# A change to a kernel

A Trainium2 kernel in Tile. Each change is traced through the code before it is run; then its result is given, and at the end why.

## The inputs

From the reference program:

~~~python
D_MODEL = 1024
BATCH = 1
SEQ = 512
DEPTH = 1
HEAD_DIM = 64
ROPE_DIM = HEAD_DIM // 4
ROPE_THETA = 500000.0
DIFF_HEADS = 4
DIFF_V_DIM = 2 * HEAD_DIM
NSA_HEADS = 8
NSA_KV_HEADS = 2
NSA_GROUP = NSA_HEADS // NSA_KV_HEADS
N_BRANCH = 3
CMP_BLOCK = 32
CMP_STRIDE = 16
CMP_HIDDEN = 4 * HEAD_DIM
SEL_BLOCK = 64
SEL_TOP_N = 16
WINDOW = 512
D_FF = 2816
Q_BLOCK = 128
SEL_Q_CHUNK = 64
MIX_WIDTH = DIFF_HEADS * DIFF_V_DIM + NSA_HEADS * HEAD_DIM
IN_SIZES = (DIFF_HEADS * 2 * HEAD_DIM, DIFF_HEADS * 2 * HEAD_DIM, DIFF_HEADS * DIFF_V_DIM,
            NSA_HEADS * HEAD_DIM) + (NSA_KV_HEADS * HEAD_DIM,) * 6 + (NSA_HEADS * N_BRANCH,)
IN_WIDTH = sum(IN_SIZES)
EPS = 1e-6
NEG_INF = -1e30
FORCE_SCORE = 1e9
kernel_name = "hymba_diffattn_nsa_macaron_layer"
_drawn_inputs = setup_inputs
def setup_inputs(seed: int = 0) -> dict:
    key = jax.random.key(seed)
    ks = jax.random.split(key, 26)
    f32 = jnp.float32
    L = DEPTH
    def w(k, shape, fan_in):
        return jax.random.normal(k, shape, f32) * fan_in ** -0.5
    def gain(k, n):
        return 1.0 + 0.1 * jax.random.normal(k, (L, n), f32)
    return {
        'x': jax.random.normal(ks[0], (BATCH, SEQ, D_MODEL), f32),
        'ff1_norm_pre': gain(ks[1], D_MODEL),
        'ff1_w_gate': w(ks[2], (L, D_MODEL, D_FF), D_MODEL),
        'ff1_w_up': w(ks[3], (L, D_MODEL, D_FF), D_MODEL),
        'ff1_w_down': w(ks[4], (L, D_FF, D_MODEL), D_FF),
        'ff1_norm_post': gain(ks[5], D_MODEL),
        'mix_norm_pre': gain(ks[6], D_MODEL),
        'w_in': w(ks[7], (L, D_MODEL, IN_WIDTH), D_MODEL),
        'lambda_q1': 0.1 * jax.random.normal(ks[8], (L, HEAD_DIM), f32),
        'lambda_k1': 0.1 * jax.random.normal(ks[9], (L, HEAD_DIM), f32),
        'lambda_q2': 0.1 * jax.random.normal(ks[10], (L, HEAD_DIM), f32),
        'lambda_k2': 0.1 * jax.random.normal(ks[11], (L, HEAD_DIM), f32),
        'diff_subln': gain(ks[12], DIFF_V_DIM),
        'cmp_pe_k': 0.1 * jax.random.normal(ks[13], (L, CMP_BLOCK, HEAD_DIM), f32),
        'cmp_k_w1': w(ks[14], (L, CMP_BLOCK * HEAD_DIM, CMP_HIDDEN), CMP_BLOCK * HEAD_DIM),
        'cmp_k_w2': w(ks[15], (L, CMP_HIDDEN, HEAD_DIM), CMP_HIDDEN),
        'cmp_pe_v': 0.1 * jax.random.normal(ks[16], (L, CMP_BLOCK, HEAD_DIM), f32),
        'cmp_v_w1': w(ks[17], (L, CMP_BLOCK * HEAD_DIM, CMP_HIDDEN), CMP_BLOCK * HEAD_DIM),
        'cmp_v_w2': w(ks[18], (L, CMP_HIDDEN, HEAD_DIM), CMP_HIDDEN),
        'w_out': w(ks[19], (L, MIX_WIDTH, D_MODEL), MIX_WIDTH),
        'mix_norm_post': gain(ks[20], D_MODEL),
        'ff2_norm_pre': gain(ks[21], D_MODEL),
        'ff2_w_gate': w(ks[22], (L, D_MODEL, D_FF), D_MODEL),
        'ff2_w_up': w(ks[23], (L, D_MODEL, D_FF), D_MODEL),
        'ff2_w_down': w(ks[24], (L, D_FF, D_MODEL), D_FF),
        'ff2_norm_post': gain(ks[25], D_MODEL),
    }
def setup_inputs(seed=0):
    import zlib
    import numpy as np
    out = dict(_drawn_inputs(seed))
    spreads = {}
    factors = {'lambda_k1': 8.0, 'lambda_q2': 8.0, 'cmp_pe_k': 8.0}
    for name, (base, spread) in spreads.items():
        noise = np.random.default_rng([zlib.crc32(name.encode()), seed]).standard_normal(out[name].shape)
        drawn = base * np.exp(spread * noise) if base else spread * noise
        out[name] = jnp.asarray(drawn.astype(out[name].dtype))
    for name, factor in factors.items():
        out[name] = (out[name] * factor).astype(out[name].dtype)
    return out
~~~

## The kernel

This version passes the check below. Parts that the changes do not touch are left out, as marked.

~~~python
import math
from contextlib import ExitStack
import concourse.bass as bass
import concourse.tile as tile
from concourse import mybir
from concourse.masks import make_identity
from concourse._compat import with_exitstack
F32 = mybir.dt.float32
F32R = mybir.dt.float32r
BF16 = mybir.dt.bfloat16
AF = mybir.ActivationFunctionType
ALU = mybir.AluOpType
AX = mybir.AxisListType
P = 128
D = 1024
S = 512
KT = D // P
NT = S // P
# ... lines 19 to 21 left out
DH = 64
NH = 8
NG = 2
HG = 4
DIFF_H = 4
NCB = 31
CHID = 256
# ... lines 29 to 33 left out
RING = 6
class Stream:
    def __init__(self, nc, raw, ring, ahead):
        self.nc, self.raw, self.ring, self.ahead = nc, raw, ring, ahead
        self.specs, self.made, self.taken = [], [], 0
    def add(self, src, a, b, pool=None, tag="ring", bufs=RING):
        self.specs.append((src, a, b, pool, tag, bufs))
    def _make(self):
        nc = self.nc
        i = len(self.made)
        src, a, b, pool, tag, bufs = self.specs[i]
        n = a * b
        raw = self.raw.tile([P, 1024], F32, name=f"raw{i}", tag="raw", bufs=4)
        rv = raw[:, :n].rearrange("p (a b) -> p a b", a=a)
        nc.sync.dma_start(rv, src)
        t = (pool or self.ring).tile([P, 2, 1024], F32R, name=f"wp{i}", tag=tag, bufs=bufs)
        nc.scalar.copy(t[:, 0, :n], raw[:, :n])
        nc.vector.tensor_sub(t[:, 1, :n], raw[:, :n], t.bitcast(F32)[:, 0, :n])
        self.made.append(tuple(t[:, j, :n].rearrange("p (a b) -> p a b", a=a) for j in range(2)))
    def prefetch(self, n):
        while len(self.made) < min(len(self.specs), n):
            self._make()
    def next(self):
        self.prefetch(self.taken + self.ahead)
        w = self.made[self.taken]
        self.made[self.taken] = None
        self.taken += 1
        return w
@with_exitstack
def layer(ctx: ExitStack, tc: tile.TileContext, io, out):
    nc = tc.nc
    cst = ctx.enter_context(tc.tile_pool(name="cst", bufs=1))
    sb = ctx.enter_context(tc.tile_pool(name="sb", bufs=1))
    ident = cst.tile([P, P], F32, name="ident")
    make_identity(nc, ident)
    identb = cst.tile([P, P], BF16, name="identb")
    nc.vector.tensor_copy(identb, ident)
# ... lines 71 to 77 stand in the diff
        return sb.tile(shape, dtype, name=name, tag="S", bufs=14)
    def small(name, shape, dtype=F32):
# ... lines 80 to 86 stand in the diff
    ws = Stream(nc, sb, sb, RING - 1)
    def add_ffn(f):
        for c in range(NF):
            for w in ("gate", "up"):
                ws.add(io[f"{f}_w_{w}"][0, :, c * P:(c + 1) * P].rearrange("(k p) f -> p k f", p=P), KT, P)
        for c in range(NF):
            ws.add(io[f"{f}_w_down"][0, c * P:(c + 1) * P, :].rearrange("p (a b) -> p a b", a=2), 2, 512)
    def add_in(c0, n):
        for j in range(4):
            ws.add(io["w_in"][0, 256 * j:256 * (j + 1), c0:c0 + n].rearrange("(k p) f -> p k f", p=P), 2, n)
    add_ffn("ff1")
    add_in(2048, 512)
    add_in(2560, 280)
    for w in "kv":
        for j in range(4):
            ws.add(io[f"cmp_{w}_w1"][0, 512 * j:512 * (j + 1), :].rearrange("(k p) f -> p k f", p=P), 4, CHID)
# ... lines 103 to 109 stand in the diff
        w = ss.shape[-1]
        ms = small("ms", [P, w])
        nc.vector.tensor_scalar(ms, ss, second if second is not None else 0.0, n * EPS, op0=ALU.add, op1=ALU.add)
        r = small("r", [P, w])
        nc.gpsimd.tensor_tensor(r, ms, mhalf[:, :w], op=ALU.pow)
        return r
    def split(hi, lo, src):
        nc.scalar.copy(hi, src)
        nc.vector.tensor_sub(lo, src, hi.bitcast(F32))
    def new_xT(name):
        return [[slot8(f"{name}{p}{j}") for j in range(2)] for p in "hl"]
    def prenorm(t, g, xT, bank):
        x = x_res[t]
        junk = slot2("junk", [P, D], BF16)
        ss = small("ss", [P, 1])
        nc.scalar.activation(junk, x, AF.Square, accum_out=ss)
# ... lines 126 to 137 stand in the diff
        for j in range(2):
            junk = slot2("junk", [P, 512], BF16)
            nc.scalar.activation(junk, y[j], AF.Square, accum_out=ss[:, j:j + 1])
        r = rstd(ss[:, 0:1], D, ss[:, 1:2])
        for j in range(2):
            sl = slice(j * 512, (j + 1) * 512)
            tmp = slot2("tmp", [P, 512])
            nc.vector.scalar_tensor_tensor(tmp, y[j], r, g[:, sl], op0=ALU.mult, op1=ALU.mult)
            nc.vector.tensor_add(x[:, sl], x[:, sl], tmp)
    def mm3(ps, a, b, start, stop):
# ... lines 148 to 154 stand in the diff
        def chunk(c, wg, wu, t0, t1):
            n = t1 - t0
            ps = []
            for w in (wg, wu):
                p = bank("gu")[:, :n]
                for k in range(KT):
                    mm3(p, (w[0][:, k, :], w[1][:, k, :]),
                        tuple(xT[s][k // 4][:, k % 4, t0:t1] for s in range(2)), k == 0, k == KT - 1)
                ps.append(p)
            sg = slot2("sg", [P, 512])
# ... lines 165 to 173 stand in the diff
        def split_h(c):
            hh, hl = slot2("hh", [P, S], F32R), slot2("hl", [P, S], F32R)
            split(hh, hl, hv(c))
            return hh, hl
        def down(c, t, a, w):
            sl = slice(t * P, (t + 1) * P)
            for s, r in ((0, 0), (0, 1), (1, 0)):
                for j in range(2):
                    nc.tensor.matmul(y[t][j], a[s][:, sl], w[r][:, j, :], start=c == 0 and s + r == 0,
                                     stop=c == NF - 1 and s == 1)
        for c in range(NF - TAIL):
            a, w = split_h(c), ws.next()
            for t in range(NT):
                down(c, t, a, w)
        aw = [(split_h(c), ws.next()) for c in range(NF - TAIL, NF)]
        for t in range(NT):
            for c in range(TAIL):
                down(NF - TAIL + c, t, *aw[c])
            after(t, y[t])
    for t in range(NT):
        x = sb.tile([P, D], F32, name=f"x{t}", tag="x", bufs=4)
        nc.sync.dma_start(x, io["x"][0, t * P:(t + 1) * P, :])
        x_res.append(x)
        if t == 0:
            g1 = gain("ff1_norm_pre", math.sqrt(D))
            ws.prefetch(2)
    trig = cst.tile([P, NT, 4, 8], F32, name="trig")
    cmask = cst.tile([P, NT, 33], F32, name="cmask")
    dmask = cst.tile([P, P], F32, name="dmask")
    with tc.tile_pool(name="ps1", bufs=1, space=bass.MemoryType.PSUM, reuse_waits="tile") as ps1:
# ... lines 204 to 233 stand in the diff
    nc.vector.tensor_copy(cmb, cmask[:, :, None, :32].to_broadcast([P, NT, HG, 32]))
    lamt = slot2("lamt", [P, 4, DH])
    for j, n in enumerate(("lambda_q1", "lambda_k1", "lambda_q2", "lambda_k2")):
        nc.sync.dma_start(lamt[:, j, :], bass.AP(tensor=io[n].tensor, offset=io[n].offset, ap=[[0, P], [1, DH]]))
    lp = slot2("lp", [P, 2, DH])
    nc.vector.tensor_mul(lp, lamt[:, 0::2, :], lamt[:, 1::2, :])
    ls = cst.tile([P, 2], F32, name="ls")
    nc.vector.tensor_reduce(ls, lp, axis=AX.X, op=ALU.add)
    le = cst.tile([P, 2], F32, name="le")
    nc.scalar.activation(le, ls, AF.Exp)
    nlam = cst.tile([P, 1], F32, name="nlam")
    nc.vector.tensor_sub(nlam, le[:, 1:2], le[:, 0:1])
    nc.vector.tensor_scalar(nlam, nlam, 1.0, -LAMBDA_INIT, op0=ALU.mult, op1=ALU.add)
    gsub = cst.tile([P, 2 * DH], F32, name="gsub")
# ... lines 248 to 273 stand in the diff
            nc.tensor.transpose(ps[:, j * P:(j + 1) * P], dup[:, j0 + j].rearrange("p a b -> p (a b)"), ident)
        return ps[:, :n * P].rearrange("p (n q) -> p n q", n=n)
    def stacked(dst, ps):
        nc.scalar.copy(dst, ps)
        nc.vector.tensor_sub(dst[DH:], ps[DH:], dst.bitcast(F32)[DH:])
    kT = [slot4(f"kT{b}", [P, NG, S], F32R) for b in range(2)]
    vN = [[slot2(f"v{b}{p}", [P, NT, P], F32R) for p in "hl"] for b in range(2)]
    kc2 = slot4("kc2", [P, 4, 256])
# ... lines 282 to 340 stand in the diff
        u = slot2("gu", [M, CHID])
        nc.vector.tensor_mul(u, pre, pre)
        nc.vector.tensor_scalar(u, u, 0.044715, 1.0, op0=ALU.mult, op1=ALU.add)
# ... lines 344 to 349 stand in the diff
        hT = [slot2(f"hT{p}", [P, 2, M], F32R) for p in "hl"]
# ... lines 351 to 380 stand in the diff
        nc.tensor.matmul(ps[:, :L], q[:, 0, h, :], k[:, :L], start=True, stop=False)
        nc.tensor.matmul(ps[:, :L], q[:, 1, h, :], k[:, :L], start=False, stop=False)
        nc.tensor.matmul(ps[:, L - P:L], identb, dmb, start=False, stop=True)
        return ps[:, :L]
    def exps(ps, i, total):
        L = (i + 1) * P
        nm = small("nm", [P, 1])
        nc.vector.tensor_reduce(nm, ps, axis=AX.X, op=ALU.max, negate=True)
        p = slot2("p", [P, S])
# ... lines 390 to 408 stand in the diff
            nc.vector.tensor_reduce(l, pc, axis=AX.X, op=ALU.add)
            cf = small("cf", [P, HG])
# ... lines 411 to 495 stand in the diff
        nc.vector.tensor_reduce(ss, sq, axis=AX.X, op=ALU.add)
# ... lines 497 to 530 stand in the diff
            return ps2.tile([P, 512], F32, name=name, tag="b", bufs=8)
        def after2(t, y):
            if t == 0:
# ... lines 534 to 540 stand in the diff
        "ff2_w_down", "ff2_norm_post"]
def _constants(np):
    f = np.float32
    inv = f(500000.0) ** (-np.arange(0, 16, 2, dtype=f) / f(16))
    ang = np.arange(S, dtype=f)[:, None] * inv[None, :]
    cos, sin = np.cos(ang), np.sin(ang)
    trig = np.stack([cos, sin, cos * f(0.125), sin * f(0.125)], axis=1).astype(f)
    t = np.arange(S)[:, None]
    c = np.arange(32)[None, :]
    valid = (16 * c + 31 <= t) & (c < NCB)
# ... lines 551 to 554 left out
def kernel(**inputs):
# ... lines 556 to 561 left out
    io = {n: nc.dram_tensor(n, a.shape, F32, kind="ExternalInput").ap() for n, a in arrays.items()}
    out = nc.dram_tensor("out", (1, S, D), F32, kind="ExternalOutput").ap()
    with tile.TileContext(nc) as tc:
        layer(tc, io, out)
    r = run_bass_kernel_spmd(nc, [arrays], core_ids=[0])
    return r.results[0]["out"]
~~~

## The check

Each version is built for the chip and then run in the instruction-level simulator with its race detector on. The run must end, and the outputs must be finite and agree with the reference within bounds. A version can fail by a data race, a semaphore race, a deadlock, NaN or inf, wrong values, a read of memory that it has not written, or a refusal by the build. The simulator fills memory that was never written with NaN and refuses most reads of bytes that still belong to an earlier tile. Tile gives a tile its slot at its first write; tiles of one tag take their slots in the order in which the code first writes them, while other ready work may be reordered; a deadlock over slots is found when the kernel is built. The race detector takes semaphore waits and drains, with what follows from them, as order. Queue order serves between TensorE's matmuls and transposes, except in the row-tile case below; on another engine it does not order a compute instruction's write after an earlier compute instruction's read, whatever the distance. It also counts as data races, when nothing orders them, two engines on one PSUM bank and 32-partition quadrant, reads included; two matmuls from different row tiles of one tiling mode into one bank and quadrant; and two Pool instructions in which different Q7 cores both read or both write the same 16 partitions, the cores being counted from each operand's start partition. A wait on an engine's compute instruction covers its earlier compute instructions. Most reads of SBUF or PSUM bytes last written under another tensor's name are refused, padding included.

## Change 1, to the kernel above

~~~diff
--- before.py
+++ after.py
@@ -71,7 +71,7 @@
     mhalf = cst.tile([P, 4], F32, name="mhalf")
     nc.vector.memset(mhalf, -0.5)
     def slot8(name, dtype=F32R):
-        return sb.tile([P, 4, 512], dtype, name=name, tag="A", bufs=10)
+        return sb.tile([P, 4, 512], dtype, name=name, tag="A", bufs=11)
     def slot4(name, shape, dtype=F32):
         return sb.tile(shape, dtype, name=name, tag="M", bufs=5)
     def slot2(name, shape, dtype=F32):
@@ -80,7 +80,7 @@
         return sb.tile(shape, dtype, name=name, tag="sm", bufs=24)
     x_res = []
     def gain(name, factor):
-        g = sb.tile([P, D], F32, name=name + "_g", tag="g", bufs=2)
+        g = slot4(name + "_g", [P, D])
         nc.sync.dma_start(g, bass.AP(tensor=io[name].tensor, offset=io[name].offset, ap=[[0, P], [1, D]]))
         nc.vector.tensor_scalar(g, g, factor, None, op0=ALU.mult)
         return g
@@ -103,7 +103,7 @@
     for c0 in (1536, 512, 1024, 0):
         add_in(c0, 512)
     for k in (4, 5, 6, 7, 0, 1, 2, 3):
-        tag = {} if k not in (2, 3) else dict(tag="A", bufs=10)
+        tag = {} if k not in (2, 3) else dict(tag="A", bufs=11)
         ws.add(io["w_out"][0, k * P:(k + 1) * P, :].rearrange("p (a b) -> p a b", a=2), 2, 512, **tag)
     add_ffn("ff2")
     def rstd(ss, n, second=None):
@@ -126,12 +126,14 @@
         r = rstd(ss, D)
         xn = slot4("xn", [P, D])
         nc.vector.scalar_tensor_tensor(xn, x, r, g, op0=ALU.mult, op1=ALU.mult)
-        for j in range(2):
-            ps = bank(f"xt{j}")
-            for k in range(4):
-                nc.tensor.transpose(ps[:, k * P:(k + 1) * P], xn[:, (4 * j + k) * P:(4 * j + k + 1) * P], ident)
-            sl = slice(t * P, (t + 1) * P)
-            split(xT[0][j][:, :, sl], xT[1][j][:, :, sl], ps.rearrange("p (k q) -> p k q", k=4))
+        def transposes():
+            for j in range(2):
+                ps = bank(f"xt{j}")
+                for k in range(4):
+                    nc.tensor.transpose(ps[:, k * P:(k + 1) * P], xn[:, (4 * j + k) * P:(4 * j + k + 1) * P], ident)
+                sl = slice(t * P, (t + 1) * P)
+                split(xT[0][j][:, :, sl], xT[1][j][:, :, sl], ps.rearrange("p (k q) -> p k q", k=4))
+        return transposes
     def postnorm(t, y, g):
         x = x_res[t]
         ss = small("ss2", [P, 2])
@@ -148,7 +150,7 @@
         nc.tensor.matmul(ps, a[0], b[0], start=start, stop=False)
         nc.tensor.matmul(ps, a[0], b[1], start=False, stop=False)
         nc.tensor.matmul(ps, a[1], b[0], start=False, stop=stop)
-    def ffn(f, xT, bank, after):
+    def ffn(f, xT, bank, between, after):
         h = [slot8(f"{f}h{j}", F32) for j in range((NF + 3) // 4)]
         def hv(c):
             return h[c // 4][:, c % 4, :]
@@ -165,9 +167,10 @@
             nc.scalar.activation(sg[:, :n], ps[0], AF.Silu)
             nc.vector.tensor_mul(hv(c)[:, t0:t1], sg[:, :n], ps[1])
         w = [(ws.next(), ws.next()) for _ in range(HEAD)]
-        for t0 in (0, S // 2):
+        for j in range(2):
+            between(j)
             for c in range(HEAD):
-                chunk(c, *w[c], t0, t0 + S // 2)
+                chunk(c, *w[c], j * S // 2, (j + 1) * S // 2)
         for c in range(HEAD, NF):
             chunk(c, ws.next(), ws.next(), 0, S)
         y = [[bank("y") for _ in range(2)] for _ in range(NT)]
@@ -204,30 +207,38 @@
         def bank1(name):
             return ps1.tile([P, 512], F32, name=name, tag="b", bufs=8)
         xT = new_xT("xa")
-        for t in range(NT):
-            prenorm(t, g1, xT, bank1)
+        todo = [prenorm(t, g1, xT, bank1) for t in range(NT)]
+        def between(j):
+            for f in todo[2 * j:2 * j + 2]:
+                f()
         xTm = []
+        turn = []
         def after1(t, y):
             if t == 0:
                 xTm.append(new_xT("xb"))
                 after1.g = (gain("ff1_norm_post", 0.5 * math.sqrt(D)), gain("mix_norm_pre", math.sqrt(D)))
             postnorm(t, y, after1.g[0])
-            prenorm(t, after1.g[1], xTm[0], bank1)
-        ffn("ff1", xT, bank1, after1)
+            turn.append(prenorm(t, after1.g[1], xTm[0], lambda n: bt(n)))
+            if t in (2, 3):
+                turn.pop(0)()
+        psm = []
+        def bp(name):
+            return bank1(name) if not psm else psm[0].tile([P, 512], F32, name=name, tag="p", bufs=2)
+        def bs(name):
+            return psm[0].tile([P, 512], F32, name=name, tag="s", bufs=3)
+        def bt(name):
+            return bank1(name) if not psm else psm[0].tile([P, 512], F32, name=name, tag="t", bufs=2)
+        def by(name):
+            return bs(name)
+        def bv(name):
+            return psm[0].tile([P, 512], F32, name=name, tag="v", bufs=1)
+        ffn("ff1", xT, bank1, between, after1)
         xT = xTm[0]
     nc.sync.dma_start(trig, io["trig"].rearrange("(t p) a b -> p t a b", p=P))
     nc.sync.dma_start(cmask, io["cmask"].rearrange("(t p) c -> p t c", p=P))
     nc.sync.dma_start(dmask, io["dmask"])
     mp = ExitStack()
-    psm = mp.enter_context(tc.tile_pool(name="psm", bufs=1, space=bass.MemoryType.PSUM, reuse_waits="tile"))
-    def bp(name):
-        return psm.tile([P, 512], F32, name=name, tag="p", bufs=2)
-    def bs(name):
-        return psm.tile([P, 512], F32, name=name, tag="s", bufs=3)
-    def bt(name):
-        return psm.tile([P, 512], F32, name=name, tag="t", bufs=2)
-    def bv(name):
-        return psm.tile([P, 512], F32, name=name, tag="v", bufs=1)
+    psm.append(mp.enter_context(tc.tile_pool(name="psm", bufs=1, space=bass.MemoryType.PSUM, reuse_waits="tile")))
     dmb = cst.tile([P, P], BF16, name="dmb")
     nc.vector.tensor_copy(dmb, dmask)
     cmb = cst.tile([P, NT, HG, 32], BF16, name="cmb")
@@ -248,26 +259,26 @@
     nc.sync.dma_start(gsub, bass.AP(tensor=io["diff_subln"].tensor, offset=io["diff_subln"].offset,
                                     ap=[[0, P], [1, 2 * DH]]))
     nc.vector.tensor_scalar(gsub, gsub, math.sqrt(2 * DH) * (1.0 - LAMBDA_INIT), None, op0=ALU.mult)
+    def project_k(ps, t, w, n, j):
+        for k in (2 * j, 2 * j + 1):
+            sl = slice(t * P, (t + 1) * P)
+            mm3(ps[:, :n], tuple(xT[s][k // 4][:, k % 4, sl] for s in range(2)),
+                tuple(w[j][s][:, k % 2, :] for s in range(2)), k == 0, k == KT - 1)
     def project(t, w, n):
         ps = bp("pr")
-        for k in range(KT):
-            sl = slice(t * P, (t + 1) * P)
-            mm3(ps[:, :n], tuple(xT[s][k // 4][:, k % 4, sl] for s in range(2)),
-                tuple(w[k // 2][s][:, k % 2, :] for s in range(2)), k == 0, k == KT - 1)
+        for j in range(4):
+            project_k(ps, t, w, n, j)
         return ps
-    def rope_dup(dup, src, t, n, scaled):
-        sv = src.rearrange("p (n d) -> p n d", d=DH)
-        nc.scalar.activation(dup, sv[:, :, None, :].to_broadcast([P, n, 2, DH]), AF.Copy,
-                             scale=0.125 if scaled else 1.0)
-        xr = sv[:, :, :16].rearrange("p n (a b) -> p n a b", a=2)
-        o = 2 if scaled else 0
+    def rope(dst, src, t, n, o):
+        r = dst.shape[2]
+        xr = src.rearrange("p (n d) -> p n d", d=DH)[:, :, :16].rearrange("p n (a b) -> p n a b", a=2)
         cs = slot2("cs", [P, 2, n, 2, 8])
         for j in range(2):
             nc.vector.tensor_mul(cs[:, j], xr, trig[:, t, o + j, None, None, :].to_broadcast([P, n, 2, 8]))
-        nc.vector.tensor_sub(dup[:, :, :, 0:8], cs[:, 0, :, 0, None, :].to_broadcast([P, n, 2, 8]),
-                             cs[:, 1, :, 1, None, :].to_broadcast([P, n, 2, 8]))
-        nc.vector.tensor_add(dup[:, :, :, 8:16], cs[:, 0, :, 1, None, :].to_broadcast([P, n, 2, 8]),
-                             cs[:, 1, :, 0, None, :].to_broadcast([P, n, 2, 8]))
+        def half(j, a):
+            return cs[:, j, :, a, None, :].to_broadcast([P, n, r, 8])
+        nc.vector.tensor_sub(dst[:, :, :, 0:8], half(0, 0), half(1, 1))
+        nc.vector.tensor_add(dst[:, :, :, 8:16], half(0, 1), half(1, 0))
     def transposed(dup, j0, n):
         ps = bt("tp")
         for j in range(n):
@@ -282,59 +293,55 @@
     gates = cst.tile([P, NT, NH, 3], F32, name="gates")
     def keys(b, t, src):
         dup = slot2("kdup", [P, NG, 2, DH])
-        rope_dup(dup, src, t, NG, False)
-        ps = transposed(dup, 0, NG)
-        stacked(kT[b][:, :, t * P:(t + 1) * P], ps)
-    w = [ws.next() for _ in range(4)]
-    for t in range(NT):
+        nc.scalar.copy(dup, src.rearrange("p (n d) -> p n d", d=DH)[:, :, None, :].to_broadcast([P, NG, 2, DH]))
+        rope(dup, src, t, NG, 0)
+        return lambda: stacked(kT[b][:, :, t * P:(t + 1) * P], transposed(dup, 0, NG))
+    def group_a(t, w):
         ps = project(t, w, 512)
         cd = slot2("cdup", [P, 4, 2, DH])
         nc.scalar.copy(cd, ps[:, :256].rearrange("p (n d) -> p n d", d=DH)[:, :, None, :].to_broadcast([P, 4, 2, DH]))
-        keys(0, t, ps[:, 256:384])
+        kt = keys(0, t, ps[:, 256:384])
         split(vN[0][0][:, t, :], vN[0][1][:, t, :], ps[:, 384:512])
-        pc = transposed(cd, 0, 4)
-        us = slice(t * DH, (t + 1) * DH)
-        nc.scalar.copy(kc2[:DH, :, us], pc[:DH, :, 0::2])
-        nc.vector.tensor_copy(kc2[DH:, :, us], pc[DH:, :, 1::2])
-    w = [ws.next() for _ in range(4)]
-    for t in range(NT):
+        def rest():
+            pc = transposed(cd, 0, 4)
+            us = slice(t * DH, (t + 1) * DH)
+            nc.scalar.copy(kc2[:DH, :, us], pc[:DH, :, 0::2])
+            nc.vector.tensor_copy(kc2[DH:, :, us], pc[DH:, :, 1::2])
+            kt()
+        return rest
+    def group_b(t, w):
         ps = project(t, w, 280)
-        keys(1, t, ps[:, 0:128])
+        kt = keys(1, t, ps[:, 0:128])
         split(vN[1][0][:, t, :], vN[1][1][:, t, :], ps[:, 128:256])
         gt = gates[:, t].rearrange("p h b -> p (h b)")
         nc.scalar.activation(gt, ps[:, 256:280], AF.Exp, scale=-1.0)
         nc.vector.tensor_scalar(gt, gt, 1.0, 1.0, op0=ALU.mult, op1=ALU.add)
         nc.vector.reciprocal(gt, gt)
         nc.vector.tensor_scalar(gates[:, t, :, 0], gates[:, t, :, 0], cmask[:, t, 32:33], None, op0=ALU.mult)
+        return kt
     M = NG * NCB
     kcT = cst.tile([P, NG, 32], F32R, name="kcT")
     nc.vector.memset(kcT.bitcast(F32), 0.0)
     vc = [cst.tile([32, NG, DH], F32R, name=f"vc{p}") for p in "hl"]
-    for i, n in enumerate("kv"):
+    def windows(i, n):
         pe = cst.tile([P, 16], F32, name=f"pe{n}")
         a = io[f"cmp_pe_{n}"]
         nc.sync.dma_start(pe, bass.AP(tensor=a.tensor, offset=a.offset, ap=[[1, P], [P, 16]]))
-        w2r = slot2("w2r", [P, 2, DH])
-        nc.sync.dma_start(w2r, io[f"cmp_{n}_w2"][0].rearrange("(k p) d -> p k d", p=P))
-        dup = 2 if n == "k" else 1
-        w2 = [slot2("w2", [P, 2, dup, DH], F32R) for p in "hl"]
-        split(w2[0], w2[1], w2r[:, :, None, :].to_broadcast([P, 2, dup, DH]))
         X = slot8(f"X{n}", F32R).rearrange("p a b -> p (a b)").rearrange("p (s r) -> p s r", s=2)
-        X = X[:, :, :16 * M].rearrange("p s (j g c) -> p s j g c", j=16, g=NG)
         xr = slot4(f"xr{n}", [P, 16, NG, NCB])
         for g in range(NG):
             base = kc2[:, 2 * i + g, :]
             win = bass.AP(tensor=base.tensor, offset=base.offset, ap=[base.ap[0], [1, 16], [8, NCB]])
             nc.vector.tensor_add(xr[:, :, g, :], win, pe[:, :, None].to_broadcast([P, 16, NCB]))
-        flat = xr.rearrange("p j g c -> p (j g c)")
-        Xf = X.rearrange("p s j g c -> p s (j g c)")
-        split(Xf[:, 0], Xf[:, 1], flat)
+        split(X[:, 0, :16 * M], X[:, 1, :16 * M], xr.rearrange("p j g c -> p (j g c)"))
+        return X
+    def hidden(X):
         ps = bp("cm")
         for j in range(4):
             w = ws.next()
             for q in range(4):
                 k = 4 * j + q
-                mm3(ps[:M, :CHID], tuple(X[:, s, k].rearrange("p g c -> p (g c)") for s in range(2)),
+                mm3(ps[:M, :CHID], tuple(X[:, s, k * M:(k + 1) * M] for s in range(2)),
                     tuple(w[s][:, q, :] for s in range(2)), k == 0, k == 15)
         pre = slot2("pre", [M, CHID])
         nc.scalar.copy(pre, ps[:M, :CHID])
@@ -344,6 +351,13 @@
         nc.vector.tensor_mul(u, u, pre)
         nc.scalar.activation(u, u, AF.Tanh, scale=math.sqrt(2.0 / math.pi))
         nc.vector.scalar_tensor_tensor(u, u, 1.0, pre, op0=ALU.add, op1=ALU.mult)
+        return u
+    def compressed(n, u):
+        w2r = slot2("w2r", [P, 2, DH])
+        nc.sync.dma_start(w2r, io[f"cmp_{n}_w2"][0].rearrange("(k p) d -> p k d", p=P))
+        dup = 2 if n == "k" else 1
+        w2 = [slot2("w2", [P, 2, dup, DH], F32R) for p in "hl"]
+        split(w2[0], w2[1], w2r[:, :, None, :].to_broadcast([P, 2, dup, DH]))
         pt = bt("ht")
         for k in range(2):
             nc.tensor.transpose(pt[:, k * DH:k * DH + M], u[:, k * P:(k + 1) * P], ident[:M, :M])
@@ -351,30 +365,33 @@
         pv = pt[:, :2 * DH].rearrange("p (k m) -> p k m", k=2)[:, :, :M]
         nc.scalar.activation(hT[0], pv, AF.Copy, scale=0.5)
         nc.vector.scalar_tensor_tensor(hT[1], pv, 0.5, hT[0].bitcast(F32), op0=ALU.mult, op1=ALU.subtract)
-        ps = bp("c2")
-        if n == "k":
-            for k in range(2):
-                mm3(ps[:, :M], tuple(w2[s][:, k].rearrange("p a d -> p (a d)") for s in range(2)),
-                    tuple(hT[s][:, k, :] for s in range(2)), k == 0, k == 1)
-            stacked(kcT[:, :, :NCB], ps[:, :M].rearrange("p (g c) -> p g c", g=NG))
-        else:
-            for g in range(NG):
+        def rest():
+            ps = bt("c2")
+            if n == "k":
                 for k in range(2):
-                    mm3(ps[:NCB, g * DH:(g + 1) * DH], tuple(hT[s][:, k, g * NCB:(g + 1) * NCB] for s in range(2)),
-                        tuple(w2[s][:, k, 0, :] for s in range(2)), k == 0, k == 1)
-            split(vc[0][:NCB], vc[1][:NCB], ps[:NCB, :P].rearrange("p (g d) -> p g d", g=NG))
-    def queries(t, w):
-        ps = project(t, w, 512)
+                    mm3(ps[:, :M], tuple(w2[s][:, k].rearrange("p a d -> p (a d)") for s in range(2)),
+                        tuple(hT[s][:, k, :] for s in range(2)), k == 0, k == 1)
+                stacked(kcT[:, :, :NCB], ps[:, :M].rearrange("p (g c) -> p g c", g=NG))
+            else:
+                for g in range(NG):
+                    for k in range(2):
+                        mm3(ps[:NCB, g * DH:(g + 1) * DH],
+                            tuple(hT[s][:, k, g * NCB:(g + 1) * NCB] for s in range(2)),
+                            tuple(w2[s][:, k, 0, :] for s in range(2)), k == 0, k == 1)
+                split(vc[0][:NCB], vc[1][:NCB], ps[:NCB, :P].rearrange("p (g d) -> p g d", g=NG))
+        return rest
+    qT, qd, dk, dv = {}, {}, [], []
+    def doubled(src, t, scaled):
         dup = slot4("qdup", [P, NH, 2, DH])
-        rope_dup(dup, ps, t, NH, True)
+        nc.scalar.activation(dup, src.rearrange("p (n d) -> p n d", d=DH)[:, :, None, :].to_broadcast([P, NH, 2, DH]),
+                             AF.Copy, scale=0.125 if scaled else 1.0)
+        rope(dup, src, t, NH, 2 if scaled else 0)
         return dup
-    def queries_T(dup):
-        q = slot8("qT")
-        qv = q.rearrange("p a b -> p (a b)").rearrange("p (s h q) -> p s h q", s=2, h=NH)
+    def queries_T(key):
+        q = slot8("qT").rearrange("p a b -> p (a b)").rearrange("p (s h q) -> p s h q", s=2, h=NH)
         for j in range(2):
-            pt = transposed(dup, 4 * j, 4)
-            split(qv[:, 0, 4 * j:4 * j + 4, :], qv[:, 1, 4 * j:4 * j + 4, :], pt)
-        return qv
+            split(q[:, 0, 4 * j:4 * j + 4, :], q[:, 1, 4 * j:4 * j + 4, :], transposed(qd[key], 4 * j, 4))
+        qT[key] = q
     def scores(q, h, k, i):
         L = (i + 1) * P
         ps = bs("sc")
@@ -390,19 +407,19 @@
         nc.scalar.activation(p[:, :L], ps, AF.Exp, bias=nm, accum_out=total)
         return p
     oN = slot8("oN", F32)
-    def nsa(i, q):
-        qs = slice(i * P, (i + 1) * P)
-        for g in range(NG):
-            acc = bv("acc")
-            gt = gates[:, i, g * HG:(g + 1) * HG, :]
+    accs = {}
+    def nsa_compressed(i, g):
+        st = {}
+        def s():
+            q, gt = qT["n", i], gates[:, i, g * HG:(g + 1) * HG, :]
             sc = bs("sc")[:, :HG * 32].rearrange("p (h c) -> p h c", h=HG)
             for h in range(HG):
-                for s in range(2):
-                    nc.tensor.matmul(sc[:, h, :], q[:, s, g * HG + h, :], kcT[:, g, :], start=h + s == 0, stop=False)
+                for e in range(2):
+                    nc.tensor.matmul(sc[:, h, :], q[:, e, g * HG + h, :], kcT[:, g, :], start=h + e == 0, stop=False)
             nc.tensor.matmul(sc, identb, cmb[:, i], start=False, stop=True)
             mx = small("mx", [P, HG])
             nc.vector.tensor_reduce(mx, sc, axis=AX.X, op=ALU.max)
-            pc = slot2("pc", [P, HG, 32])
+            pc = st["p"] = slot2("pc", [P, HG, 32])
             nc.vector.tensor_sub(pc, sc, mx[:, :, None].to_broadcast([P, HG, 32]))
             nc.scalar.activation(pc, pc, AF.Exp)
             l = small("l", [P, HG])
@@ -411,85 +428,94 @@
             nc.vector.reciprocal(cf, l)
             nc.vector.tensor_mul(cf, cf, gt[:, :, 0])
             nc.vector.tensor_mul(pc, pc, cf[:, :, None].to_broadcast([P, HG, 32]))
+        def t():
             pt = bt("ct")[:32]
             for h in range(HG):
-                nc.tensor.transpose(pt[:, h * P:(h + 1) * P], pc[:, h, :], ident)
-            ch, cl = slot2("ch", [32, S], F32R), slot2("cl", [32, S], F32R)
-            split(ch, cl, pt)
-            mm3(acc[:DH], tuple(vc[s][:NCB, g, :] for s in range(2)), (ch[:NCB], cl[:NCB]), True, False)
-            for b in range(2):
-                l = small("l", [P, HG])
-                p = [exps(scores(q, g * HG + h, kT[b][:, g, :], i), i, l[:, h:h + 1]) for h in range(HG)]
+                nc.tensor.transpose(pt[:, h * P:(h + 1) * P], st["p"][:, h, :], ident)
+            st["t"] = slot2("ch", [32, S], F32R), slot2("cl", [32, S], F32R)
+            split(*st["t"], pt)
+        def v():
+            acc = accs[i, g] = bv("acc")
+            mm3(acc[:DH], tuple(vc[e][:NCB, g, :] for e in range(2)), tuple(x[:NCB] for x in st["t"]), True, False)
+        return [(0.9, s)], [(0.5, t), (0.65, v)]
+    def nsa_full(i, g, b):
+        st = {"p": []}
+        L = (i + 1) * P
+        def s(h):
+            if h == 0:
+                st["l"] = small("l", [P, HG])
+            sc = scores(qT["n", i], g * HG + h, kT[b][:, g, :], i)
+            st["p"].append(exps(sc, i, st["l"][:, h:h + 1]))
+            if h == HG - 1:
                 cf = small("cf", [P, HG])
-                nc.vector.reciprocal(cf, l)
-                nc.vector.tensor_mul(cf, cf, gt[:, :, 1 + b])
-                L = (i + 1) * P
-                for h in range(HG):
-                    nc.vector.tensor_scalar(p[h][:, :L], p[h][:, :L], cf[:, h:h + 1], None, op0=ALU.mult)
-                for kb in range(i + 1):
-                    pt = bt("pt")
-                    for h in range(HG):
-                        nc.tensor.transpose(pt[:, h * P:(h + 1) * P], p[h][:, kb * P:(kb + 1) * P], ident)
-                    th, tl = slot2("th", [P, S], F32R), slot2("tl", [P, S], F32R)
-                    split(th, tl, pt)
-                    mm3(acc[:DH], tuple(vN[b][s][:, kb, g * DH:(g + 1) * DH] for s in range(2)), (th, tl),
-                        False, b == 1 and kb == i)
-            av = acc[:DH].rearrange("p (a e q) -> p a e q", a=2, e=2)
-            nc.scalar.copy(oN[:DH, 2 * g:2 * g + 2, qs], av[:, :, 0, :])
-            nc.vector.tensor_copy(oN[DH:, 2 * g:2 * g + 2, qs], av[:, :, 1, :])
-    w = [ws.next() for _ in range(4)]
-    qd = [queries(t, w) for t in range(2)]
-    for i in range(NT):
-        if i + 2 < NT:
-            qd.append(queries(i + 2, w))
-        nsa(i, queries_T(qd[i]))
-    dk = [slot8(f"dk{j}") for j in range(2)]
-    w = [ws.next() for _ in range(4)]
-    for t in range(NT):
-        ps = project(t, w, 512)
-        dup = slot4("qdup", [P, NH, 2, DH])
-        rope_dup(dup, ps, t, NH, False)
-        for j in range(2):
-            stacked(dk[j][:, :, t * P:(t + 1) * P], transposed(dup, 4 * j, 4))
-    dv = [slot8(f"dv{p}") for p in "hl"]
-    w = [ws.next() for _ in range(4)]
-    for t in range(NT):
-        split(dv[0][:, t, :], dv[1][:, t, :], project(t, w, 512))
-    w = [ws.next() for _ in range(4)]
-    qd = [queries(t, w) for t in range(NT)]
-    oT = [[slot8(f"oT{p}{j}") for j in range(2)] for p in "hl"]
-    split(oT[0][1], oT[1][1], oN)
-    def diff(i, q):
-        o = slot2("o", [P, DIFF_H, P])
+                nc.vector.reciprocal(cf, st["l"])
+                nc.vector.tensor_mul(cf, cf, gates[:, i, g * HG:(g + 1) * HG, 1 + b])
+                for p, j in zip(st["p"], range(HG)):
+                    nc.vector.tensor_scalar(p[:, :L], p[:, :L], cf[:, j:j + 1], None, op0=ALU.mult)
+        def t(kb):
+            pt = bt("pt")
+            for h in range(HG):
+                nc.tensor.transpose(pt[:, h * P:(h + 1) * P], st["p"][h][:, kb * P:(kb + 1) * P], ident)
+            st["t", kb] = slot2("th", [P, S], F32R), slot2("tl", [P, S], F32R)
+            split(*st["t", kb], pt)
+        def v(kb):
+            acc = accs[i, g]
+            mm3(acc[:DH], tuple(vN[b][e][:, kb, g * DH:(g + 1) * DH] for e in range(2)), st["t", kb],
+                False, b == 1 and kb == i)
+            if b == 1 and kb == i:
+                qs = slice(i * P, (i + 1) * P)
+                av = acc[:DH].rearrange("p (a e q) -> p a e q", a=2, e=2)
+                nc.scalar.copy(oN[:DH, 2 * g:2 * g + 2, qs], av[:, :, 0, :])
+                nc.vector.tensor_copy(oN[DH:, 2 * g:2 * g + 2, qs], av[:, :, 1, :])
+        first = [(0.06 + 0.107 * (i + 1), lambda h=h: s(h)) for h in range(HG)]
+        second = [(0.45, lambda: t(0))]
+        for kb in range(1, i + 1):
+            second += [(0.45, lambda kb=kb: t(kb)), (0.65, lambda kb=kb: v(kb - 1))]
+        return first, second + [(0.65, lambda: v(i))]
+    oT = []
+    od = {}
+    def diff(i, h):
+        st = {"p": []}
         L = (i + 1) * P
-        for hp in range(2):
-            acc = bv("acc").rearrange("p (h d) -> p h d", h=2)
-            for e in range(2):
-                h = 2 * hp + e
-                l = small("l", [P, 2])
-                p = []
-                for m in range(2):
-                    j = 2 * h + m
-                    p.append(exps(scores(q, j, dk[j // 4][:, j % 4, :], i), i, l[:, m:m + 1]))
+        def s(m):
+            if m == 0:
+                st["l"] = small("l", [P, 2])
+                if h == 0:
+                    od[i] = slot2("o", [P, DIFF_H, P])
+            j = 2 * h + m
+            sc = scores(qT["d", i], j, dk[j // 4][:, j % 4, :], i)
+            st["p"].append(exps(sc, i, st["l"][:, m:m + 1]))
+            if m == 1:
+                p = st["p"]
                 r = small("cf", [P, 2])
-                nc.vector.reciprocal(r, l)
+                nc.vector.reciprocal(r, st["l"])
                 nc.vector.tensor_mul(r[:, 1:2], r[:, 1:2], nlam)
                 nc.vector.tensor_scalar(p[0][:, :L], p[0][:, :L], r[:, 0:1], None, op0=ALU.mult)
                 nc.vector.scalar_tensor_tensor(p[0][:, :L], p[1][:, :L], r[:, 1:2], p[0][:, :L],
                                                op0=ALU.mult, op1=ALU.add)
-                pt = bt("pt")
-                for kb in range(i + 1):
-                    nc.tensor.transpose(pt[:, kb * P:(kb + 1) * P], p[0][:, kb * P:(kb + 1) * P], ident)
-                th, tl = slot2("th", [P, S], F32R), slot2("tl", [P, S], F32R)
-                split(th[:, :L], tl[:, :L], pt[:, :L])
-                for kb in range(i + 1):
-                    vs = slice(h * P, (h + 1) * P)
-                    ks = slice(kb * P, (kb + 1) * P)
-                    first, last = e == 0 and kb == 0, e == 1 and kb == i
-                    nc.tensor.matmul(acc[:, e, 0:P], th[:, ks], dv[0][:, kb, vs], start=first, stop=False)
-                    nc.tensor.matmul(acc[:, e, 0:P], th[:, ks], dv[1][:, kb, vs], start=False, stop=False)
-                    nc.tensor.matmul(acc[:, e, 0:P], tl[:, ks], dv[0][:, kb, vs], start=False, stop=last)
-            nc.scalar.copy(o[:, 2 * hp:2 * hp + 2, :], acc[:, :, :P])
+        def t():
+            pt = bt("pt")
+            for kb in range(i + 1):
+                nc.tensor.transpose(pt[:, kb * P:(kb + 1) * P], st["p"][0][:, kb * P:(kb + 1) * P], ident)
+            st["t"] = slot2("th", [P, S], F32R), slot2("tl", [P, S], F32R)
+            split(st["t"][0][:, :L], st["t"][1][:, :L], pt[:, :L])
+        def v():
+            if h % 2 == 0:
+                accs["d", i] = bv("acc").rearrange("p (h d) -> p h d", h=4)
+            acc = accs["d", i][:, h % 2, :]
+            th, tl = st["t"]
+            vs = slice(h * P, (h + 1) * P)
+            for kb in range(i + 1):
+                ks = slice(kb * P, (kb + 1) * P)
+                nc.tensor.matmul(acc, th[:, ks], dv[0][:, kb, vs], start=h % 2 == 0 and kb == 0, stop=False)
+                nc.tensor.matmul(acc, th[:, ks], dv[1][:, kb, vs], start=False, stop=False)
+                nc.tensor.matmul(acc, tl[:, ks], dv[0][:, kb, vs], start=False, stop=h % 2 == 1 and kb == i)
+            if h % 2 == 1:
+                nc.scalar.copy(od[i][:, h - 1:h + 1, :], accs["d", i][:, :2, :])
+        first = [(0.06 + 0.107 * (i + 1), lambda m=m: s(m)) for m in range(2)]
+        return first, [(0.11 * (i + 1), t), (0.32 * (i + 1), v)]
+    def diff_norm(i):
+        o = od[i]
         sq = slot2("sq", [P, DIFF_H, P])
         nc.scalar.activation(sq, o, AF.Square)
         ss = small("ss4", [P, DIFF_H])
@@ -497,34 +523,191 @@
         r = rstd(ss, 2 * DH)
         for h in range(DIFF_H):
             nc.vector.scalar_tensor_tensor(o[:, h, :], o[:, h, :], r[:, h:h + 1], gsub, op0=ALU.mult, op1=ALU.mult)
+    def diff_T(i):
+        if not oT:
+            oT.extend([slot8(f"oT{p}{j}") for j in range(2)] for p in "hl")
+            split(oT[0][1], oT[1][1], oN)
         pt = bt("ot")
         for h in range(DIFF_H):
-            nc.tensor.transpose(pt[:, h * P:(h + 1) * P], o[:, h, :], ident)
+            nc.tensor.transpose(pt[:, h * P:(h + 1) * P], od[i][:, h, :], ident)
         sl = slice(i * P, (i + 1) * P)
         split(oT[0][0][:, :, sl], oT[1][0][:, :, sl], pt.rearrange("p (h q) -> p h q", h=4))
     wo = {}
-    def out_proj(t):
+    def out_proj(t, done):
         sl = slice(t * P, (t + 1) * P)
-        y = [bs("y") for _ in range(2)]
-        for k in (4, 5, 6, 7, 0, 1, 2, 3):
+        y = []
+        def step(k):
+            if k == 4:
+                y.extend(by("y") for _ in range(2))
             if k not in wo:
                 wo[k] = ws.next()
             for s, r in ((0, 0), (0, 1), (1, 0)):
                 for j in range(2):
                     nc.tensor.matmul(y[j], oT[s][k // 4][:, k % 4, sl], wo[k][r][:, j, :],
                                      start=k == 4 and s + r == 0, stop=k == 3 and s == 1)
-        return y
+            if k == 3:
+                done(t, y)
+        return [(1.3, lambda k=k: step(k)) for k in (4, 5, 6, 7, 0, 1, 2, 3)]
     xTf = []
     def after_mix(t, y):
         if t == 0:
             after_mix.g = (gain("mix_norm_post", math.sqrt(D)), gain("ff2_norm_pre", math.sqrt(D)))
             xTf.append(new_xT("xc"))
         postnorm(t, y, after_mix.g[0])
-        prenorm(t, after_mix.g[1], xTf[0], bt)
+        turn.append(prenorm(t, after_mix.g[1], xTf[0], lambda n: bt(n)))
+    def projection(get, t, n, then):
+        st = {}
+        def step(k):
+            if k == 0:
+                st["ps"] = bp("pr")
+            project_k(st["ps"], t, get(), n, k)
+            if k == 3:
+                then(st["ps"])
+        return [(1.3, lambda k=k: step(k)) for k in range(4)]
+    def group(n, then):
+        w = []
+        def get():
+            if not w:
+                w.extend(ws.next() for _ in range(4))
+            return w
+        steps, late = [], None
+        for t in range(NT):
+            box = []
+            p = projection(get, t, n, lambda ps, t=t, box=box: box.append(then(t, ps)))
+            if late is not None:
+                p.insert(2, late)
+            steps += p
+            late = (0.9, lambda box=box: box[0] and box[0]())
+        return steps, late
+    def weave(main, fill):
+        tm, tf = sum(c for c, _ in main), sum(c for c, _ in fill)
+        dm = df = 0.0
+        fill = list(fill)
+        for c, f in main:
+            f()
+            dm += c
+            while fill and df * tm < dm * tf:
+                df += fill[0][0]
+                fill.pop(0)[1]()
+        for _, f in fill:
+            f()
+    def merge(a, b):
+        r = []
+        ta, tb = sum(c for c, _ in a) or 1, sum(c for c, _ in b) or 1
+        ia = ib = 0
+        ca = cb = 0.0
+        while ia < len(a) or ib < len(b):
+            if ib >= len(b) or (ia < len(a) and ca / ta <= cb / tb):
+                ca += a[ia][0]
+                r.append(a[ia])
+                ia += 1
+            else:
+                cb += b[ib][0]
+                r.append(b[ib])
+                ib += 1
+        return r
+    def run(steps):
+        for _, f in steps:
+            f()
+    w = [ws.next() for _ in range(4)]
+    late = []
+    for t in range(NT):
+        late.append(group_a(t, w))
+        if t < 2:
+            turn.pop(0)()
+        if t:
+            late.pop(0)()
+    wb = [ws.next() for _ in range(4)]
+    lb = [group_b(0, wb)]
+    late.pop(0)()
+    X = [windows(0, "k"), windows(1, "v")]
+    for t in range(1, NT):
+        lb.append(group_b(t, wb))
+        lb.pop(0)()
+    uk = hidden(X[0])
+    lb.pop(0)()
+    uv = hidden(X[1])
+    ck = compressed("k", uk)
+    def then_q(t, ps):
+        qd["n", t] = doubled(ps, t, True)
+    def then_dk(t, ps):
+        if t == 0:
+            dk.extend(slot8(f"dk{j}") for j in range(2))
+        dup = doubled(ps, t, False)
+        def rest():
+            for j in range(2):
+                stacked(dk[j][:, :, t * P:(t + 1) * P], transposed(dup, 4 * j, 4))
+        return rest
+    def then_dv(t, ps):
+        if t == 0:
+            dv.extend(slot8(f"dv{p}") for p in "hl")
+        split(dv[0][:, t, :], dv[1][:, t, :], ps)
+    dqn = []
+    def then_dq(t, ps):
+        if t == 0:
+            dqn.append(slot8("dqn", F32))
+        v = dqn[0][:, t, :].rearrange("p (n r d) -> p n r d", n=NH, r=1)
+        nc.scalar.mul(v[:, :, 0, :], ps.rearrange("p (n d) -> p n d", d=DH), 0.125)
+        rope(v, ps, t, NH, 2)
+    def diff_dup(t):
+        dup = slot4("qdup", [P, NH, 2, DH])
+        v = dqn[0][:, t, :].rearrange("p (n d) -> p n d", d=DH)
+        nc.scalar.copy(dup, v[:, :, None, :].to_broadcast([P, NH, 2, DH]))
+        qd["d", t] = dup
+    gq, _ = group(512, then_q)
+    per = len(gq) // NT
+    nq_steps = [gq[0:4], gq[4:9], gq[9:14], gq[14:19]]
+    run(nq_steps[0])
+    cv = compressed("v", uv)
+    ck()
+    run(nq_steps[1])
+    cv()
+    queries_T(("n", 0))
+    fill = nq_steps[2] + nq_steps[3]
+    for then in (then_dk, then_dv, then_dq):
+        steps, tail = group(512, then)
+        fill += steps + [tail]
+    main, second = [], []
     for i in range(NT):
-        diff(i, queries_T(qd[i]))
-    for t in range(NT):
-        after_mix(t, out_proj(t))
+        units = [u for g in range(NG) for u in (nsa_compressed(i, g), nsa_full(i, g, 0), nsa_full(i, g, 1))]
+        for n, (a, b) in enumerate(units):
+            main += merge(a, second)
+            second = b
+            if n == len(units) - 2 and i + 1 < NT:
+                main.append((0.9, lambda i=i: queries_T(("n", i + 1))))
+    main += second
+    weave(main, fill)
+    diff_dup(0)
+    queries_T(("d", 0))
+    main, second = [], []
+    for i in range(NT):
+        for h in range(DIFF_H):
+            a, b = diff(i, h)
+            main += merge(a, second)
+            second = b
+            if h == 0:
+                if i:
+                    main.append((0, lambda i=i: diff_norm(i - 1)))
+                if i + 1 < NT:
+                    main.append((0, lambda i=i: diff_dup(i + 1)))
+            if h == 2:
+                if i:
+                    main.append((0.45, lambda i=i: diff_T(i - 1)))
+                if i + 1 < NT:
+                    main.append((0.9, lambda i=i: queries_T(("d", i + 1))))
+                if i:
+                    main += out_proj(i - 1, after_mix)
+                if i > 1:
+                    main.append((0.9, lambda: turn.pop(0)()))
+    main += second
+    run(main)
+    diff_norm(3)
+    last = out_proj(3, after_mix)
+    run(last[:4])
+    diff_T(3)
+    run(last[4:6])
+    turn.pop(0)()
+    run(last[6:])
     mp.close()
     with tc.tile_pool(name="ps2", bufs=1, space=bass.MemoryType.PSUM, reuse_waits="tile") as ps2:
         def bank2(name):
@@ -534,7 +717,12 @@
                 after2.g = gain("ff2_norm_post", 0.5 * math.sqrt(D))
             postnorm(t, y, after2.g)
             nc.sync.dma_start(out[0, t * P:(t + 1) * P, :], x_res[t])
-        ffn("ff2", xTf[0], bank2, after2)
+        def between2(j):
+            if j:
+                turn.pop(0)()
+        def bt(name):
+            return bank2(name)
+        ffn("ff2", xTf[0], bank2, between2, after2)
 _INS = ["x", "ff1_norm_pre", "ff1_w_gate", "ff1_w_up", "ff1_w_down", "ff1_norm_post", "mix_norm_pre", "w_in",
         "lambda_q1", "lambda_k1", "lambda_q2", "lambda_k2", "diff_subln", "cmp_pe_k", "cmp_k_w1", "cmp_k_w2",
         "cmp_pe_v", "cmp_v_w1", "cmp_v_w2", "w_out", "mix_norm_post", "ff2_norm_pre", "ff2_w_gate", "ff2_w_up",
~~~

### Trace

1. Hunks in order.
 - `slot8` tag "A" goes from 10 to 11 bufs, and so does the A-tagged part of the stream (`k` in `(2, 3)`).
 - `gain` moves from tag "g" (2 bufs) to `slot4`, tag "M" (5).
 - `prenorm` returns `transposes`, so `xn` (M) lives until it is called. `ffn` gains `between`. `after1` queues in `turn`.
 - The `bp/bs/bt/by/bv` closures choose ps1 or psm. `rope` splits off from the copy. `group_a`, `group_b`, `windows`, `hidden` and `compressed` return late parts.
 - Attention becomes weighted steps (`weave`, `merge`). New A tile `dqn`. The diff `acc` is taken with h=4. `out_proj` becomes eight steps interleaved with `diff`, its `y` in PSUM tag "s" (3).
 - `between2` and a second `bt` serve ff2.

2. Space. A slot is 4*512*4 = 8 KiB, so A grows by 8 KiB. Dropping "g" frees 2*4 KiB = 8 KiB. Net zero.

3. M in ff1. `g1` and the xn0..xn3 that `todo` makes are 5 of 5. `between(0)` frees xn0 and xn1, `between(1)` the others. In `after1`, gpost, gpre, xn0, xn1, xn2 make 5 at t=2. The pop then frees xn0 and xn3 takes its place at t=3. xn2 and xn3 remain for the `group_a` loop, popped after t=0 and t=1, before `project` reads columns t=2 and t=3. Counts agree.

4. M in the mixer start: kc2, kT[0], xrk, xrv, kT[1] = 5. After the windows only kT[0] and kT[1] stay, leaving three for `qdup`.

5. Weave positions. Main cost for i=0..3 is 12.07, 18.18, 24.3, 29.5, in all 84.1. Fill is 12.2 + 3*24.4 = 85.4, so fill runs about level with main. `queries_T(("n",1))` is at main 8.3, while the qd for t=3 is written at fill 12.2. The dup of dk t=0 comes at 17.4, with kT0, kT1, qd2, qd3 live: 5. Each dk dup is read by its `late` (end 20.9) before the next dup (23.5). M holds.

6. A in the weave. xb 4, oN 1, dk 2, dv 2 and two qT at about main 45.5: 11. `dqn` is first written at fill 66.2, when i=3 is running and one qT is live: 4+1+1+2+2+1 = 11. Full, but it fits.

7. PSUM groups in `diff`: `start=h % 2 == 0 and kb == 0` clears the bank once. The second head writes disjoint columns with clear bits and overwrites. That agrees with the Trainium skill's PSUM page on two groups in one bank. `rope` reads one PSUM tensor and one SBUF tensor, and `dst` with r=1 has matching shapes. Operands are legal.

8. A in the diff phase. xb is done. Before `diff_T(0)`, at i=1 h==2, live are oN, dqn, dk0, dk1, dv h, dv l, qT d1 = 7. `diff_T(0)` writes four oT tiles and its split reads oN for the last time: 10 remain. `queries_T(("d", 2))` then writes qT d2: 11 of 11. dqn is still needed by `diff_dup(3)`, emitted at i=2 h==0. qT d1 is still needed by `diff(1, 3)`, whose scores are emitted after `main += out_proj(i - 1, after_mix)`.

9. Which stream tiles does `out_proj(0)` create? Let W be the index of k=4. `self.prefetch(self.taken + self.ahead)` with ahead 5 makes up to W+4 (k=0) at step k=4, W+5 (k=1) at k=5, W+6 (k=2) at k=6 and W+7 (k=3) at k=7. The last two have tag "A". The ring's six slots hold k=4,5,6,7,0,1. So the twelfth and thirteenth A tiles are asked for while 11 are live.

10. Can a live A tile be released without them?
 - dk, dv, oT: used by later diffs and by `out_proj` itself. No.
 - qT d1: needs both scores of `diff(1, 3)`. Step k=4 opened two `by("y")` tiles in tag "s" (3 bufs), kept until `postnorm`. One slot remains. Score m=0 takes it and `exps` must read it into `p` before m=1 can have it.
 - `p` is tag "S" and `nm` tag "sm". `postnorm(0)`, called at step k==3 inside `done(t, y)`, earlier in the code, writes "ss2" (sm) and "junk" (S) first. Both are fed by `y`, complete only after `wo[2]` and `wo[3]` are multiplied.
 - Tiles of one tag are first written in code order, so `nm` and `p` of `diff(1, 3)` stand behind tiles that need `wo[2]`. qT d1 stays.
 - dqn: `diff_dup(3)` writes a `qdup` in M, behind `xn` of `prenorm(0)`, which also waits on `postnorm(0)`. It stays.
 - qT d2: its scores at i=2 stand later still in tags "s", "sm" and "S". It stays.

11. Is the eleven possibly one too many? oN was already left out, and so were xb and qT d0, whose last scores were in i=0. dqn spans all four t in one tile, so earlier dups do not free it. Even if dqn were counted out, k=3 would need another slot, with qT d1 held as above. The count stands.

12. Remaining places. `turn` pops match appends: xn0 at i=2, xn1 at i=3, xn2 before `last[6:]`, xn3 in `between2(1)`, ahead of columns 256 and up. `diff_T(3)` precedes step k=0, which reads oT[.][0]. The later `bt` binding sends xn3's transposes to ps2. Nothing there is met before step 10.

13. Weighing. The ring is: `wo[2]`'s write waits for an A slot, the slot waits for qT d1 or dqn, these wait for `nm`/`p`/`qdup` behind `postnorm(0)` and `prenorm(0)`, and those wait for `y`, which needs `wo[2]`. It does not depend on timing, and slots are resolved at build, ahead of any simulated value. The forecast is a deadlock over slots found when the kernel is built.

Verdict before the run: it deadlocks (chance of passing: 7 in 100).

### Result

The version deadlocked.

~~~text
DeadlockException: Deadlock detected!
Tile wp106_5707 (needed by I-5708, InstTensorCopy from kernel.py::50) is waiting for a slot of tag 'ring' of pool 'sb' (bufs=6); all of that tag's slots are held by wp100_4907, wp101_4912, wp102_5663, wp103_5674, wp98_4897, wp99_4902.
Tile raw108_5727 (needed by I-5728, InstDMACopy from kernel.py::48) is waiting for a slot of tag 'raw' of pool 'sb' (bufs=4); all of that tag's slots are held by raw104_5683, raw105_5694, raw106_5705, raw107_5716.
Tile wp104_5685 (needed by I-5686, InstTensorCopy from kernel.py::50) is waiting for a slot of tag 'A' of pool 'sb' (bufs=11); all of that tag's slots are held by dk0_3857, dk1_3858, dqn_4994, dvh_4494, dvl_4495, oTh0_5631, oTh1_5632, oTl0_5633, oTl1_5634, qT_5465, qT_5644.
Tile sc_5806 (needed by I-5807, InstMatmult from kernel.py::398) is waiting for a slot of tag 's' of pool 'psm' (bufs=3); all of that tag's slots are held by sc_5784, y_5659, y_5660.
If the tiles on a line above must be live at the same time, raise bufs= for their tag or give some of them another tag.
  line 752, in kernel: with tile.TileContext(nc) as tc:
~~~

## Trying a fix

Step 10 of the trace found it, with step 8's eleven: `wp104` is `wo[2]`, the listed `qT_5465` and `qT_5644` are d1 and d2, and `sc_5806` waits in tag `s` behind `sc_5784`, `y_5659` and `y_5660`. The repair tried here lets d1 and `dqn` go before `out_proj(0)`.

~~~diff
--- before.py
+++ after.py
@@ -679,4 +679,5 @@
     weave(main, fill)
     diff_dup(0)
+    diff_dup(1)
     queries_T(("d", 0))
     main, second = [], []
@@ -689,7 +690,7 @@
                 if i:
                     main.append((0, lambda i=i: diff_norm(i - 1)))
-                if i + 1 < NT:
-                    main.append((0, lambda i=i: diff_dup(i + 1)))
-            if h == 2:
+                if i + 2 < NT:
+                    main.append((0, lambda i=i: diff_dup(i + 2)))
+            if h == DIFF_H - 1:
                 if i:
                     main.append((0.45, lambda i=i: diff_T(i - 1)))
@@ -698,9 +699,9 @@
                 if i:
                     main += out_proj(i - 1, after_mix)
-                if i > 1:
-                    main.append((0.9, lambda: turn.pop(0)()))
     main += second
     run(main)
     diff_norm(3)
+    turn.pop(0)()
+    turn.pop(0)()
     last = out_proj(3, after_mix)
     run(last[:4])
~~~

With every score of `diff(i, .)` written first, tag A holds `dk` 2, `dv` 2, `oT` 4, one `qT` and `wo` 2: 11. The early pops would have hidden a second deadlock, as `xc` wants four more A tiles, so they move behind `run(main)`: 4 + 2 + 4 = 10. M then peaks at two gains and xn0 to xn2, 5 of 5. No tile grows. Values or races never simulated so far remain the main risk. Chance of passing: 82 in 100.

The patched version passed the check.

The pass confirms the reordered version as a whole; it was not run on a chip. It cures the slot cycle with no extra buffer. Given up are `diff_T`, `out_proj` and `queries_T` ahead of the fourth head's score steps, and the turns of xn0 and xn1 inside `diff`. No run tested a hunk alone, so neither the need for four `xc` tiles in the early pops nor the M peak was shown separately.

## Why change 1 failed

The check's rule decides: a tile takes its slot at its first write, and tiles of one tag are first written in code order. Where no other slot of the waiting tile's tag can come free, a slot can therefore never be freed when the work that would free it needs a slot of a tag in which it stands behind work that needs the waiting tile; being written later in the code is not enough, as other ready work may be reordered. Before the change, `out_proj` ran in its own loop after all of `diff`, when `dk`, `dv` and every `qT` had had their last use, so the two A-tagged weights found slots.

On a chip. The build stops while the instructions are being ordered, so no program exists and nothing reaches a chip.

The trace in hindsight. Steps 8 to 10 decided it, and they hold. Two statements in step 1, beside the cause, are false. "`group_a`, `group_b`, `windows`, `hidden` and `compressed` return late parts" is wrong for two of them: `windows` returns the tile `X` and `hidden` returns `u`. The other is "The `bp/bs/bt/by/bv` closures choose ps1 or psm". Only `bp` and `bt` choose; `bs` and `bv` always use `psm[0]`, and `by` calls `bs`. The failing build got past the weave, as steps 3 to 6 expected. The values of step 7 were first computed in the patched version, which passed with that accumulation unchanged. Step 12 matched the pops with the appends but did not count the A tiles that the first pop writes.

To carry over. When a consumer holding several weight tiles moves into a phase whose own tiles fill a shared tag, count that tag's live tiles at the move. Then follow, tag by tag in code order, whether any holder can be released before the consumer ends. Count again for each later part that moves with it.
